# A change to a kernel

A Trainium2 kernel in Tile. Each change is traced through the code before it is run; then its result is given, and at the end why.

## The inputs

From the reference program:

~~~python
D_MODEL = 1024
BATCH = 1
SEQ = 1024
DEPTH = 2
GRID_W = 64
CTX_LEN = 256
N_MIXERS = 2
D_FF = 4 * D_MODEL
NORM_EPS = 1e-6
LRU_WIDTH = D_MODEL
LRU_HEADS = 4
LRU_BLOCK = LRU_WIDTH // LRU_HEADS
LRU_CONV = 4
LRU_CONV_LEFT = 2
LRU_C = 8.0
N_DIRS = 2
HYENA_ORDER = 2
HYENA_CONV = 3
HYENA_CONV_LEFT = 1
FILTER_BANDS = 16
FILTER_EMB = 1 + 2 * FILTER_BANDS
FILTER_HIDDEN = 64
FILTER_TARGET = 1e-2
FAST_DECAY_PCT = 0.3
SLOW_DECAY_PCT = 1.5
kernel_name = 'hybrid_rglru_hyena_diffusion_block'
~~~

The reference program's inputs, by name, type and shape:

~~~text
x: float32 [1, 1024, 1024]
c: float32 [1, 1024]
ctx: float32 [1, 256, 1024]
c_ctx: float32 [1024]
ada_w: float32 [2, 1024, 6144]
ada_b: float32 [2, 6144]
norm_g: float32 [2, 2, 1024]
mlp_w1: float32 [2, 1024, 4096]
mlp_w2: float32 [2, 4096, 1024]
lru_w_in: float32 [1, 1024, 2048]
lru_b_in: float32 [1, 2048]
lru_conv_w: float32 [1, 4, 1024]
lru_conv_b: float32 [1, 1024]
lru_w_a: float32 [1, 2, 4, 256, 256]
lru_b_a: float32 [1, 2, 4, 256]
lru_w_i: float32 [1, 2, 4, 256, 256]
lru_b_i: float32 [1, 2, 4, 256]
lru_lambda: float32 [1, 2, 1024]
lru_w_out: float32 [1, 1024, 1024]
lru_b_out: float32 [1, 1024]
hy_w_in: float32 [1, 1024, 3072]
hy_b_in: float32 [1, 3072]
hy_conv_w: float32 [1, 3, 3072]
hy_conv_b: float32 [1, 3072]
hy_fw1: float32 [1, 33, 64]
hy_fb1: float32 [1, 64]
hy_fw2: float32 [1, 64, 64]
hy_fb2: float32 [1, 64]
hy_fw3: float32 [1, 64, 64]
hy_fb3: float32 [1, 64]
hy_fw4: float32 [1, 64, 4096]
hy_freq: float32 [1, 64]
hy_skip: float32 [1, 2, 1024]
hy_w_out: float32 [1, 1024, 1024]
hy_b_out: float32 [1, 1024]
final_g: float32 [1024]
~~~

## The kernel

This version passes the check below. Parts that the changes do not touch are left out, as marked.

~~~python
import math
from contextlib import ExitStack
import concourse.bass as bass
import concourse.tile as tile
from concourse import mybir
from concourse._compat import with_exitstack
from concourse.masks import make_identity
F32 = mybir.dt.float32
F32R = mybir.dt.float32r
AF = mybir.ActivationFunctionType
ALU = mybir.AluOpType
PSUM = bass.MemoryType.PSUM
DRAM = bass.MemoryType.DRAM
P = 128
D = 1024
T = 1024
TC = 256
NT = 8
# ... lines 19 to 30 left out
FORD = list(range(1, 9)) + [0] + list(range(9, 16))
# ... lines 32 to 34 left out
def tile_block(ctx: ExitStack, tc: tile.TileContext, a, out, dbg=None):
# ... lines 36 to 40 left out
    misc = ctx.enter_context(tc.tile_pool(name="misc", bufs=1))
# ... lines 42 to 45 left out
    def nm(s):
        uid[0] += 1
        return f"{s}_{uid[0]}"
    def psum():
        return psp.tile([P, 512], F32, tag="ps", name=nm("ps"))
    def psum_st():
        return psa.tile([P, 512], F32, tag="st", name=nm("pst"))
# ... lines 53 to 59 left out
    def vcols(name, i, n):
        o, w = _OFF[name]
        return vec[:, o + i:o + i + n]
    ident = misc.tile([P, P], F32, name="ident")
    make_identity(nc, ident)
    onesr = misc.tile([P, P], F32R, name="ones")
    nc.vector.tensor_scalar(onesr, ident, 0.0, 1.0, op0=ALU.mult, op1=ALU.add)
    ones = onesr.bitcast(F32)
# ... lines 68 to 72 left out
    lsplit = [None, None]
    wp_ = [None]
    def open_w():
        st = ExitStack()
        wp = st.enter_context(tc.tile_pool(name=nm("wp"), bufs=3, reuse_waits="tile"))
        def load(ap, eng=nc.sync):
            raw = wp.tile([P, 1024], F32, tag="raw", name=nm("raw"), bufs=2)
            eng.dma_start(raw, ap)
            hi = wp.tile([P, 1024], F32R, tag="hi", name=nm("whi"))
# ... lines 82 to 85 left out
        wp_[0] = wp
# ... lines 87 to 89 left out
    def pin(ins):
        if pinned[0]:
            if pinned[0] is not True:
                tc.add_manual_dep(ins.ins, pinned[0], NOSYNC, reason="order")
            pinned[0] = ins.ins.name
        return ins
    def mm3(ps, wh, wl, rh, rl, start, stop):
        first = pin(nc.tensor.matmul(ps, wh, rh, start=start, stop=False))
        pin(nc.tensor.matmul(ps, wh, rl, start=False, stop=False))
        pin(nc.tensor.matmul(ps, wl, rh, start=False, stop=stop))
        return first
    def gemm(ps, w, off, rh, rl, ks, kt):
        for k in ks:
            o = off + k * P
            ins = mm3(ps, w[0][:, o:o + P], w[1][:, o:o + P], rh[k], rl[k], k == 0, k == kt - 1)
        return ins
    def gemm2(pp, w, off, rh, rl, kt):
        for k in range(kt):
            o = off + k * P
            wh, wl = w[0][:, o:o + P], w[1][:, o:o + P]
            for x, y, first, last in ((wh, rh, k == 0, False), (wh, rl, False, False), (wl, rh, False, k == kt - 1)):
                for c in range(2):
                    nc.tensor.matmul(pp[c], x, y[c][k], start=first, stop=last)
    cond = misc.tile([P, 2, 8], F32, name="cond")
    nc.scalar.activation(cond.rearrange("p a k -> p (a k)"), vcols("c", 0, 16), AF.Silu)
    mod = misc.tile([P, 2, 6, 8], F32, name="mod")
# ... lines 116 to 140 stand in the diff
        for k in range(NT):
            w = pool.tile([P, 512], F32, tag="adaw", name=nm("adaw"), bufs=2)
            c0 = j * D + h * 512
            nc.sync.dma_start(w, a["ada_w"][l, k * P:(k + 1) * P, c0:c0 + 512])
            s = cond[:, 0, k:k + 1]
            if k == 0:
                nc.vector.tensor_scalar(acc, w, s, None, op0=ALU.mult)
            else:
                nc.vector.scalar_tensor_tensor(acc, w, s, acc, op0=ALU.mult, op1=ALU.add)
        ps = psum_st()
        for t in range(4):
            nc.tensor.matmul(ps[:, t:t + 1], acc[:, t * P:(t + 1) * P], ones[:, 0:1], start=True, stop=True)
        nc.vector.tensor_tensor(mod[:, l, j, 4 * h:4 * h + 4], ps[:, 0:4], vcols("ada_b", 48 * l + 8 * j + 4 * h, 4), op=ALU.add)
    def norm_stats(pool, xs, n, keep, aside=False):
        acc = pool.tile([P, 512], F32, tag="nacc", name=nm("nacc"), bufs=2)[:, :n]
        for k in range(NT):
            norm_add(pool, acc, xs(k), k, aside)
        return norm_rms(pool, acc, n, keep)
    def norm_add(pool, acc, x, k, aside=False):
        sq = acc if k == 0 else pool.tile([P, 512], F32, tag="nsq", name=nm("nsq"), bufs=2)[:, :acc.shape[-1]]
# ... lines 161 to 166 left out
    def norm_rms(pool, acc, n, keep, pin=lambda ins: ins):
        nb = n // P
        ps = psum_st()
        for t in range(nb):
            pin(nc.tensor.matmul(ps[:, t:t + 1], acc[:, t * P:(t + 1) * P], ones[:, 0:1], start=True, stop=True))
        ms = pool.tile([P, 4], F32, tag="nms", name=nm("nms"), bufs=2)
        nc.vector.tensor_scalar(ms[:, :nb], ps[:, :nb], 1.0 / D, EPS, op0=ALU.mult, op1=ALU.add)
# ... lines 174 to 179 left out
        nc.vector.scalar_tensor_tensor(r[:, :nb], q[:, :nb], 1.5, r[:, :nb], op0=ALU.add, op1=ALU.mult)
        return r
    def norm_bcast(pool, r, n, bufs=2, pin=lambda ins: ins):
        nb = n // P
        dg = [pool.tile([P, 512], F32R, tag=t, name=nm("ndg"), bufs=bufs) for t in ("nt", "nu")]
        for t in range(nb):
            ts_ = slice(t * P, (t + 1) * P)
            nc.scalar.activation(dg[0][:, ts_], ident, AF.Identity, scale=r[:, t:t + 1])
            nc.vector.scalar_tensor_tensor(dg[1][:, ts_], ident, r[:, t:t + 1], dg[0][:, ts_].bitcast(F32), op0=ALU.mult, op1=ALU.subtract)
        rb = psum_rb()
        for t in range(2):
# ... lines 191 to 197 stand in the diff
            x = xs(k)
# ... lines 199 to 206 stand in the diff
            r = norm_stats(pool, lambda k: xs[k], n, pool) if r is None else r
            norm_apply(pool, lambda k: xs[k], r, n, scale, shift, uh, ul)
    scl = misc.tile([P, 4, 8], F32, name="scl")
    sclc = misc.tile([P, 8], F32, name="sclc")
    def make_scale(dst, g, sc):
        nc.vector.scalar_tensor_tensor(dst, sc, 1.0, g, op0=ALU.add, op1=ALU.mult)
    rn = misc.tile([P, 2, 8], F32, name="rn")
    def split(pool, tag, src, shape, bufs, hi_eng=None):
        h_ = pool.tile(shape, F32R, tag=tag + "h", name=nm(tag + "h"), bufs=bufs)
        if hi_eng == "v":
            nc.vector.tensor_copy(h_, src)
        else:
            nc.scalar.copy(h_, src)
        l_ = pool.tile(shape, F32R, tag=tag + "l", name=nm(tag + "l"), bufs=bufs)
        nc.vector.tensor_tensor(l_, src, h_.bitcast(F32), op=ALU.subtract)
        return h_, l_
    def filter_pos(fp):
        pos = fp.tile([66, 512], F32, tag="pos", name="pos")
        nc.sync.dma_start(pos, a["pos"])
# ... lines 226 to 238 left out
            s = fp.tile([P, 512], F32, tag="fs", name=nm("fs"), bufs=2)
# ... lines 240 to 249 left out
    def filter_mat(fp, h):
        lo, up = h[0:64], h[64:128]
        hh = fp.tile([P, 1024], F32, tag="hh", name="hh")
        nc.sync.dma_start(hh[0:64, 512:1024], up)
        nc.sync.dma_start(hh[64:128, 0:511], lo[:, 1:512])
        nc.sync.dma_start(hh[64:128, 1023:1024], lo[:, 0:1])
        nc.scalar.copy(hh[0:64, 0:512], lo)
        nc.vector.tensor_copy(hh[64:128, 511:1023], up)
        hpr = fp.tile([P, 2048], F32R, tag="hp", name="hp")
        hp = hpr.bitcast(F32).rearrange("p (g j t) -> p g j t", g=16, j=4)
        nc.gpsimd.memset(hp, 0.0)
        for half in range(2):
            src = hh[64 * half:64 * half + 64]
            if half:
                src = src[:, ::-1]
            src = src.rearrange("p (t m j g) -> p g m j t", t=16, m=2, j=4, g=8)
            dst = hp.rearrange("p (g m) j t -> p g m j t", m=2)[64 * half:64 * half + 64]
            for m in range(2):
                for j in range(4):
                    eng = nc.scalar.copy if j % 2 else nc.vector.tensor_copy
                    eng(dst[:, :, m, j, 16 * half:16 * half + 16], src[:, :, m, j, :])
        hph = fp.tile([P, 2048], F32R, tag="hph", name="hph")
        for q in range(4):
            cs = slice(512 * q, 512 * q + 512)
            nc.scalar.copy(hph[:, cs], hpr[:, cs].bitcast(F32))
            nc.gpsimd.tensor_tensor(hpr[:, cs], hpr[:, cs].bitcast(F32), hph[:, cs].bitcast(F32), op=ALU.subtract)
        for n, t in enumerate((hph, hpr)):
            nc.sync.dma_start(hpd[:, :, n].rearrange("g p c -> p g c"), t.bitcast(F32).rearrange("p (g c) -> p g c", g=16))
    def filters(fp):
        LAG = 2
        st = {}
        steps = [(u, g) for u in (0, 2, 1, 3) for g in list(range(1, 16)) + [0]]
        mf = fp.tile([P, 2, P], F32, name="mf")
        nc.sync.dma_start(mf, a["mf"])
        tpos = fp.tile([P, 16], F32, name="tpos")
        nc.sync.dma_start(tpos, a["tpos"])
        def fetch(u):
            w = fp.tile([P, 2, 512], F32R, tag="w4", name=nm("w4"), bufs=2)
            raw = fp.tile([P, 512], F32, tag="fe", name=nm("w4r"), bufs=2)
# ... lines 289 to 296 left out
        def head(i):
# ... lines 298 to 301 left out
            if g == 1:
                if u in (0, 1):
                    st["decay"] = fp.tile([P, 512], F32, tag="decay", name=nm("decay"), bufs=1)
                    nc.sync.dma_start(st["decay"], a["decay"][:, u * 512:(u + 1) * 512])
                st["acc", u] = fp.tile([P, 512], F32, tag="facc", name=nm("facc"), bufs=2)
            if g == 8 and i + 9 < len(steps):
                fetch(steps[i + 9][0])
            hp, w4, acc = st["hp"], st["w4", u], st["acc", u]
# ... lines 310 to 323 left out
        def tail(i):
# ... lines 325 to 330 left out
            if g == 0:
                acc = st["acc", u]
# ... lines 333 to 351 left out
        return [[pool.tile([P, n], F32, tag=f"x{c}{k}", name=nm("xl"), bufs=1) for k in range(NT)] for c, n in ((0, 512), (1, 512), (2, TC))]
# ... lines 353 to 356 left out
    TOKENS = ("B00 U00 A00 X10 S00 Z01 U01 A01 X11 S01 "
# ... lines 358 to 360 left out
    def lru(load, open_x, npool, close_n):
        su = ExitStack()
        ups = [su.enter_context(tc.tile_pool(name=f"lu{c}", bufs=1, reuse_waits="tile")) for c in range(3)]
        up = su.enter_context(tc.tile_pool(name="lu", bufs=1, reuse_waits="tile"))
        def utile(s_, c, dt=F32R):
            return ups[c].tile([P, 512], dt, tag=f"u{s_}{c}", name=nm("u"), bufs=8)
        with ExitStack() as st:
            uh, ul = [None] * 3, [None] * 3
            for c in range(2):
                uh[c], ul[c] = ([utile(s_, c) for _ in range(NT)] for s_ in "hl")
            both = [utile("", 2) for _ in range(NT)]
            uh[2], ul[2] = [t[:, :TC] for t in both], [t[:, TC:] for t in both]
            xt = x_tiles(npool)
            with ExitStack() as fst:
                fs = fst.enter_context(tc.tile_pool(name="fs", bufs=1, reuse_waits="tile"))
                first = ada_first(fs, wp_[0])
                h = filter_pos(fs)
# ... lines 378 to 380 left out
                make_scale(scl[:, 0], vcols("norm_g", 0, 8), mod[:, 0, 1])
                make_scale(sclc, vcols("norm_g", 0, 8), modc[:, 1])
                w0 = [load(a["lru_w_in"][m]) for m in (8, 9, 0)]
                for c in (1, 2):
                    x_load(xt, c)
                with tc.high_priority():
# ... lines 387 to 393 stand in the diff
            lam = vcols("lru_lambda", 0, 16)
            nc.scalar.activation(sv[0], lam, AF.Abs)
            nc.scalar.activation(sv[0], sv[0], AF.Exp, scale=-1.0)
            nc.vector.tensor_scalar(sv[1], sv[0], 2.0, None, op0=ALU.add)
            nc.vector.reciprocal(sv[1], sv[1])
# ... lines 399 to 401 left out
            for q in (17, 15, 13, 11, 9, 7, 5, 3, 1):
                nc.vector.tensor_tensor(sv[3], sv[3], sv[2], op=ALU.mult)
                nc.vector.tensor_scalar(sv[3], sv[3], 1.0 / q, None, op0=ALU.add)
            nc.vector.tensor_tensor(sv[3], sv[3], sv[1], op=ALU.mult)
            nc.vector.tensor_scalar(sv[2], lam, -1.0, 0.0, op0=ALU.mult, op1=ALU.max)
            nc.vector.scalar_tensor_tensor(sv[3], sv[3], 2.0, sv[2], op0=ALU.mult, op1=ALU.add)
            nc.vector.tensor_scalar(sp8[:, 0], sv[3], 4.0, None, op0=ALU.mult)
            nc.vector.tensor_scalar(sp8[:, 1], sv[3], -8.0, None, op0=ALU.mult)
            lt = st.enter_context(tc.tile_pool(name="lt", bufs=1, reuse_waits="tile"))
            for tag, dt, w, n in (("hf", F32, T, 1), ("T", F32, T + TC, 2), ("xl2", F32R, T + TC, 1), ("I", F32, T + TC, 2), ("R", F32, T + TC, 2),
                                  ("z", F32, T + TC, 1), ("xc", F32, T + TC, 3), ("g", F32, T, 2)):
                lt.tile([P, w], dt, tag=tag, name=nm(tag), bufs=n)
            lx = st.enter_context(tc.tile_pool(name="lx", bufs=1, side="right", reuse_waits="tile"))
            def conv(eng, dst, z, dt, w):
                zv = z.rearrange("p (r w) -> p r w", w=w)
                ov = dst.rearrange("p (r w) -> p r w", w=w)
                nc.scalar.activation(dst, z, AF.Identity, scale=vcol("lru_conv_w", 16 + dt), bias=vcol("lru_conv_b", dt))
                for tap_, so, si in ((0, slice(2, w), slice(0, w - 2)), (1, slice(1, w), slice(0, w - 1)),
                                     (3, slice(0, w - 1), slice(1, w))):
# ... lines 421 to 437 stand in the diff
                x_ = lt.tile([P, T + TC], F32, tag="xc", name=nm("xc"), bufs=3)
                with tc.high_priority():
                    conv(nc.vector, x_[:, T:], z[:, T:], dt, TC)
                    conv(nc.vector, x_[:, :T], z[:, :T], dt, 64)
# ... lines 442 to 448 stand in the diff
                zz = [lt.tile([P, T + TC], F32, tag=t, name=nm("z"), bufs=n) for t, n in (("z", 1), ("xc", 3))]
                g = lt.tile([P, T], F32, tag="g", name=nm("g"), bufs=2)
                GT[0, 0] = g
                for c in range(3):
                    n = 3 if c < 2 else 2
                    pp = [psum() for _ in range(n)]
                    pp = [p if c < 2 else p[:, :TC] for p in pp]
                    for k in range(NT):
                        for i in range(n):
                            gemm(pp[i], w0[i], 0, uh[c], ul[c], [k], NT)
                    for i in range(2):
                        nc.scalar.activation(zz[i][:, cols[c]], pp[i], AF.Identity, bias=vcol("lru_b_in", 8 + i))
                    if c < 2:
# ... lines 462 to 477 stand in the diff
                ins = nc.scalar.activation(*args, **kw)
                if alast[0]:
                    tc.add_manual_dep(ins.ins, alast[0], NOSYNC, reason="order")
                alast[0] = ins.ins.name
            def U(h, m):
# ... lines 483 to 488 stand in the diff
                    for ai in range(2):
                        tag = ("R", "I")[ai] if dt < 7 else (("xc", "z"), ("xc", "xl2"))[e][ai]
                        r = lt.tile([P, T + TC], F32, tag=tag, name=nm("r"), bufs={"z": 1, "xl2": 1, "xc": 3}.get(tag, 2))
                        b = vcol(("lru_b_a", "lru_b_i")[ai], 8 * e + dt)
                        for c in range(3):
                            if c < 2:
                                p = psum()
                            else:
                                if pcx is None:
                                    pcx = psum()
                                p = pcx[:, ai * TC:(ai + 1) * TC]
                            xh = [XC[h, k][1][:, cols[c]] for k in range(2)]
                            xl = [XC[h, k][2][:, cols[c]] for k in range(2)]
# ... lines 502 to 508 stand in the diff
                dt = 2 * h + m
                rs_ = RW[h, m]
                ws = []
                for e in range(2):
                    W = lt.tile([P, T + TC], F32, tag="T", name=nm("T"), bufs=2)
                    table(W, rs_[e][0], AF.Tanh, scale=sp8[:, 0, 8 * e + dt:8 * e + dt + 1])
                    ws.append(W)
                for e in range(2):
                    table(rs_[e][0], rs_[e][0], AF.Exp, scale=sp8[:, 1, 8 * e + dt:8 * e + dt + 1])
                for e in range(2):
                    (R, I), W = rs_[e], ws[e]
# ... lines 520 to 526 stand in the diff
                dt = 2 * h + m
                rs_, ws = RW.pop((h, m))
                for e in range(2):
                    table(ws[e], ws[e], AF.Sqrt, scale=-1.0)
                (R, I), W = rs_[0], ws[0]
                nc.vector.tensor_tensor(I, I, W, op=ALU.mult)
                nc.vector.tensor_tensor_scan(W[:, T:], R[:, T:], I[:, T:], 0.0, op0=ALU.mult, op1=ALU.add)
                hf = lt.tile([P, T], F32, tag="hf", name=nm("hf"), bufs=1)
                nc.vector.tensor_tensor_scan(hf, R[:, :T], I[:, :T], W[:, T + TC - 1:T + TC], op0=ALU.mult, op1=ALU.add)
                (R, I), W = rs_[1], ws[1]
                (nc.gpsimd if dt < 6 else nc.vector).tensor_tensor(I, I, W, op=ALU.mult)
                nc.vector.tensor_tensor_scan(W[:, ::-1], R[:, ::-1], I[:, ::-1], 0.0, op0=ALU.mult, op1=ALU.add)
                (nc.gpsimd if dt < 6 else nc.vector).tensor_tensor(hf, hf, W[:, :T], op=ALU.add)
                tap("h", hf, dt)
                (nc.gpsimd if dt < 6 else nc.vector).tensor_tensor(hf, hf, GT[h, m], op=ALU.mult)
                tap("y0", hf, dt)
                (nc.sync if dt < 6 else nc.gpsimd).dma_start(yd[dt], hf)
            yh, yl = [[], []], [[], []]
            def Y(k, c):
                y = utile("", 2, F32)
                (nc.sync if k < 6 else nc.gpsimd).dma_start(y, yd[k][:, cols[c]])
                h_, l_ = utile("h", c), utile("l", c)
                nc.scalar.copy(h_, y)
# ... lines 550 to 585 stand in the diff
            for k in late:
                nc.sync.dma_start(xs[k], a["xT"][k * P:(k + 1) * P])
        if True:
            g1 = mod[:, 0, 2]
            gb = gate_bias(g1, "lru_b_out")
            with tc.high_priority():
                for k in late:
                    nc.scalar.activation(xs[k], xs[k], AF.Identity, bias=gb[:, k:k + 1])
            def upd(m, c, ps):
                x = xs[m][:, cols[c]]
                nc.vector.scalar_tensor_tensor(x, ps, g1[:, m:m + 1], x, op0=ALU.mult, op1=ALU.add)
            for m in late:
                w = load(a["lru_w_out"][m], eng=nc.gpsimd if late.index(m) >= 2 else nc.sync)
                if m == late[-1]:
                    ps = psum()
                    gemm(ps, w, 0, yh[0], yl[0], range(6), 6)
                    upd(m, 0, ps)
                    continue
                pp = [psum(), psum()]
                gemm2(pp, w, 0, yh, yl, 6)
                for c in range(2):
                    upd(m, c, pp[c])
# ... lines 608 to 612 left out
            acc = nrm[0].tile([P, 512], F32, tag="nacc", name=nm("nacc"), bufs=2)
# ... lines 614 to 634 left out
        nc.vector.tensor_tensor(gb, g1, vcols(bname, 0, 8), op=ALU.mult)
        return gb
    def in_gemm(load, wap, n, uh, ul, use, first=3):
        ws = [load(wap(m)) for m in range(first)]
        for c in range(2):
            for m in range(first):
                ps = psum()
                for k in range(NT):
                    i0 = gemm(ps, ws[m], 0, uh[c], ul[c], [k], NT)
                    if c == 0 and (m, k) >= (first - 1, 2):
                        tc.add_manual_dep(i0.ins, spread[0].ins.name, NOSYNC, reason="order")
                use(m, c, ps)
        for m in range(first, n):
            w = load(wap(m))
            pp = [psum(), psum()]
# ... lines 650 to 652 left out
    def mlp(load, l, xs, r0, ada_step, fin=None, normed=lambda: None, hook=lambda: None):
        with ExitStack() as st:
            uh, ul = [None, None], [None, None]
            for c in (1, 0):
                if c == 0:
                    hp = st.enter_context(tc.tile_pool(name=nm("mh"), bufs=1, reuse_waits="tile"))
                up = st.enter_context(tc.tile_pool(name=nm("mu"), bufs=8, reuse_waits="tile"))
                uh[c], ul[c] = ([up.tile([P, 512], F32R, tag=f"u{s_}{c}", name=nm("u")) for _ in range(NT)] for s_ in "hl")
# ... lines 661 to 664 left out
            for fb in range(8):
                hh = [[None] * 4, [None] * 4]
                hl = [[None] * 4, [None] * 4]
# ... lines 668 to 673 left out
                    l_ = hp.tile([P, 512], F32R, tag="hl", name=nm("hl"), bufs=8)
# ... lines 675 to 686 left out
                def w2(q, mm, rnd):
                    pp = [psum() for c in rnd]
# ... lines 689 to 691 left out
                ws = {}
# ... lines 693 to 724 left out
    def hyena(load, xs, close_x, close_w, reopen_x, reopen_w):
        vst, bst = ExitStack(), ExitStack()
        units = [(0, 0), (0, 1), (1, 0), (1, 1)]
        cp = [None]
        with ExitStack() as st2:
            uh, ul = [None, None], [None, None]
            for c in range(2):
                up = st2.enter_context(tc.tile_pool(name=nm("hu"), bufs=8, reuse_waits="tile"))
                uh[c], ul[c] = ([up.tile([P, 512], F32R, tag="u" + s_, name=nm("u")) for _ in range(NT)] for s_ in "hl")
            if True:
                for c in range(2):
                    norm_split(nrm[0], [x[:, c * 512:(c + 1) * 512] for x in xs], 512, scl[:, 2], mod[:, 1, 0], uh[c], ul[c])
            gb = gate_bias(mod[:, 1, 2], "hy_b_out")
            for k in range(NT):
# ... lines 739 to 742 left out
            bp = bst.enter_context(tc.tile_pool(name="hb", bufs=1, side="right", reuse_waits="tile"))
            m1 = bp.tile([P, 2, P], F32, name="m1")
            nc.sync.dma_start(m1, a["m1"])
            V, X1, BIG = [None, None], [None, None], {}
            def vtile():
                return vp.tile([P, 8, 512], F32, tag="v", name=nm("v"))
            def s1(u, g):
                o, c = units[u]
                if g == 0 and u != 1:
                    BIG[u] = (cp[0] if u % 2 else xb).tile([P, 16, 512], F32, tag="big", name=nm("big"), bufs=1)
                for m in range(2):
                    ps = psum()
                    pin(nc.tensor.matmul(ps, m1[:, m], V[c][:, g], start=True, stop=True))
# ... lines 756 to 762 stand in the diff
            nc.vector.tensor_copy(cw[:, 3], vcols("hy_conv_b", 0, 24))
            for k in range(4):
                for o in range(2):
                    nc.vector.tensor_tensor(cw[:, k, 8 * o:8 * o + 8], cw[:, k, 8 * o:8 * o + 8], rn[:, o], op=ALU.mult)
            zp = st2.enter_context(tc.tile_pool(name="hz", bufs=1, reuse_waits="tile"))
            zt = {}
            def row(m):
                return m if m < 8 else (m + 8 if m < 16 else m - 8)
            def use(m, c, ps):
                cs = slice(c * 512, (c + 1) * 512)
                z = zp.tile([P, 512], F32, tag="z", name=nm("z"), bufs=2)
                r = row(m)
                nc.scalar.activation(z, ps, AF.Identity, bias=vcol("hy_b_in", r))
# ... lines 776 to 780 left out
                nc.vector.tensor_scalar(zo[:, cs], z, cw[:, 1, r:r + 1], cw[:, 3, r:r + 1], op0=ALU.mult, op1=ALU.add)
                nc.vector.scalar_tensor_tensor(ov[:, :, 1:], zv[:, :, :63], cw[:, 0, r:r + 1], ov[:, :, 1:], op0=ALU.mult, op1=ALU.add)
                nc.vector.scalar_tensor_tensor(ov[:, :, :63], zv[:, :, 1:], cw[:, 2, r:r + 1], ov[:, :, :63], op0=ALU.mult, op1=ALU.add)
# ... lines 784 to 788 left out
            def finish(m):
# ... lines 790 to 803 left out
                for g4 in range(2):
                    pt = psum()
                    for gg in range(4):
                        nc.tensor.transpose(pt[:, gg * P:(gg + 1) * P], src[:, 4 * g4 + gg], ident)
                    nc.scalar.copy(dst[c][:, 4 * g4:4 * g4 + 4, o:o + P], pt.rearrange("p (g d) -> p g d", g=4))
            order = list(range(15)) + list(range(16, 24)) + [15]
            in_gemm(load, lambda i: a["hy_w_in"][row(order[i])], 24, uh, ul, lambda i, c, ps: use(order[i], c, ps))
            for m in fin[-3:]:
                finish(m)
        close_w()
        with ExitStack() as st:
# ... lines 815 to 847 stand in the diff
                if o == 0:
                    if g == 0:
                        V[c] = vtile()
                    nc.vector.tensor_tensor(V[c][:, g], po, X1[c][:, g], op=ALU.mult)
                else:
                    nc.scalar.copy(V[c][:, g], po)
# ... lines 854 to 873 stand in the diff
                nc.vector.tensor_tensor(t2[lo], ps[up], kk[lo], op=ALU.mult)
                nc.vector.scalar_tensor_tensor(t2[up], ps[lo], -1.0, kk[lo], op0=ALU.mult, op1=ALU.mult)
                if f == 0:
# ... lines 877 to 899 stand in the diff
                Y[ct // 4].append(t)
                nc.sync.dma_start(t, x2d[ct])
            def back(ct):
                c, j = ct // 4, ct % 4
                yt = Y[c][j]
                xv = yt.rearrange("p (t g) -> p g t", g=8)
                for g4 in range(2):
                    pt = psum()
                    for gg in range(4):
                        pin(nc.tensor.transpose(pt[:, gg * P:(gg + 1) * P], V[c][:, 4 * g4 + gg, j * P:(j + 1) * P], ident))
                    nc.vector.tensor_tensor(xv[:, 4 * g4:4 * g4 + 4], pt.rearrange("p (g t) -> p g t", g=4),
                                            xv[:, 4 * g4:4 * g4 + 4], op=ALU.mult)
# ... lines 912 to 919 stand in the diff
                if i < 64:
                    if f == 0:
                        assert not side
                        if u == 3:
# ... lines 924 to 933 left out
                        ns, f0 = len(side), (0 if u == 0 else LAG + 1)
                    if i in late:
                        late[i]()
                    ys[i] = fstep(u, f)
                    while len(side) > ns - min(ns, -(-ns * (f - f0 + 1) // (13 - f0))):
                        side.pop(0)()
                if i >= LAG:
                    bstep((i - LAG) // 16, (i - LAG) % 16, ys.pop(i - LAG))
# ... lines 942 to 949 left out
        with ExitStack() as st:
# ... lines 951 to 955 left out
            yh, yl = [[], []], [[], []]
            last = [None]
            def ysplit(ct, th):
                y = Y[ct // 4][ct % 4][:, th * 512:(th + 1) * 512]
                h_ = yp[ct // 4].tile([P, 512], F32R, tag="yh", name=nm("yh"))
                l_ = yl0[:, 2 * ct + th] if ct < 4 else yp[1].tile([P, 512], F32R, tag="yl", name=nm("yl"))
# ... lines 962 to 969 left out
            ws = [load(a["hy_w_out"][0, 0])]
# ... lines 971 to 977 left out
            for m in range(NT):
                if m % 2 == 0 and m:
                    ws.append(load(a["hy_w_out"][0, m // 2]))
                pp = [psum(), psum()]
# ... lines 982 to 1018 left out
    def open_n():
        nst[0] = ExitStack()
        nrm[0] = nst[0].enter_context(tc.tile_pool(name=nm("nrm"), bufs=1, side="right", reuse_waits="tile"))
    def reopen_x():
        xst[0] = ExitStack()
        return xst[0].enter_context(tc.tile_pool(name=nm("xb"), bufs=1, side="right", reuse_waits="tile"))
    def reopen_w():
        wst[0], load = open_w()
        nrm[0] = wst[0].enter_context(tc.tile_pool(name=nm("nrm"), bufs=1, reuse_waits="tile"))
        nrm[0].tile([P, 8], F32, tag="shift", name=nm("shift"))
# ... lines 1029 to 1045 left out
    with ExitStack() as st:
        adap = st.enter_context(tc.tile_pool(name="adap", bufs=1, reuse_waits="tile"))
        ffst, todo = ExitStack(), []
        def normed():
            nst[0].close()
            todo.extend(filters(ffst.enter_context(tc.tile_pool(name="ff", bufs=1, side="right", reuse_waits="tile"))))
# ... lines 1052 to 1066 left out
    with ExitStack() as st:
        op = st.enter_context(tc.tile_pool(name="fo", bufs=1, reuse_waits="tile"))
        acc, rbs = {}, {}
        def fin0(m, o, n):
            c = o // 512
            if m == 0:
                acc[c] = nrm[0].tile([P, 512], F32, tag="nacc", name=nm("nacc"), bufs=2)
# ... lines 1074 to 1085 left out
def _consts():
# ... lines 1087 to 1091 left out
    t2 = 32 * (gm & 1) + 8 * (q >> 1) + (gm >> 1)
# ... lines 1093 to 1097 left out
    m2 = np.zeros((16, P, P))
    mi = np.zeros((16, P, P))
# ... lines 1100 to 1113 left out
    m2[0][:, 96:128] = np.where(r == 1, -s1, 0)
    mi[0][0:32] = np.where(r == 0, 2 * c0, 0).T
    mi[0][64:96] = np.where(r == 0, -2 * s0, 0).T
    mi[0][0] = np.where(rp == 0, 1.0, 0)
    mi[0][64] = np.where(rp == 0, alt, 0)
    mi[0][32:64] = np.where(r == 1, 2 * c1, 0).T
    mi[0][96:128] = np.where(r == 1, -2 * s1, 0).T
    mi /= N
    m2 = np.concatenate([-m2[:, :, :64], m2[:, :, 64:], m2[:, :, :64]], 2)
    mi[:, :64] *= -1
    def coef(t1, sc):
        an = 2 * np.pi * (np.outer(t1, np.arange(16)) % 32) / 32
        c = sc * np.stack([np.cos(an), -np.sin(an)], 1)
        c[:, 0, 0] = 1
        c[:, 1, 0] = (-1.0) ** t1
        return c.reshape(len(t1), 32)
    c1_, d1_ = coef(np.arange(32), 1.0), coef(np.arange(16), 2.0)
    m1 = np.zeros((2, 16, 8, 4, 32))
    md = np.zeros((2, 4, 32, 16, 8))
    mf = np.zeros((2, 4, 32, 4, 32))
    for j in range(4):
        for m in range(2):
            m1[m, :, 4 * m + j, j, :] = c1_[:16]
# ... lines 1137 to 1145 stand in the diff
    f32 = np.float32
    L = T
    t = np.linspace(0.0, 1.0, L, dtype=f32)[:, None]
    w = f32(2.0 * math.pi / L) * np.arange(L, dtype=f32)[:, None]
    bands = np.linspace(1e-4, 15, 16, dtype=f32)
    pos = np.concatenate([t, np.cos(bands * w), -np.sin(bands * w)], -1).astype(f32)
    back = (L - np.arange(L)) % L
    pos2 = np.ascontiguousarray(np.concatenate([pos[:512].T, pos[512:].T], 0))
    deltas = np.abs(np.linspace(math.log(1e-2) / 1.5, math.log(1e-2) / 0.3, D, dtype=f32))
# ... lines 1155 to 1161 stand in the diff
    def col(v):
        return np.asarray(v).reshape(-1, P).T
    def rep(v):
        v = np.asarray(v).reshape(64, 1)
        return np.concatenate([v, v], 0)
# ... lines 1167 to 1173 left out
    A["ada_w"] = np.ascontiguousarray(i["ada_w"])
# ... lines 1175 to 1230 left out
~~~

## The check

Each version is built for the chip and then run in the instruction-level simulator with its race detector on. The run must end, and the outputs must be finite and agree with the reference within bounds. A version can fail by a data race, a semaphore race, a deadlock, NaN or inf, wrong values, a read of memory that it has not written, or a refusal by the build. The simulator fills memory that was never written with NaN and refuses most reads of bytes that still belong to an earlier tile. Tile gives a tile its slot at its first write; tiles of one tag take their slots in the order in which the code first writes them, while other ready work may be reordered; a deadlock over slots is found when the kernel is built. The race detector takes semaphore waits and drains, with what follows from them, as order. Queue order serves between TensorE's matmuls and transposes, except in the row-tile case below; on another engine it does not order a compute instruction's write after an earlier compute instruction's read, whatever the distance. It also counts as data races, when nothing orders them, two engines on one PSUM bank and 32-partition quadrant, reads included; two matmuls from different row tiles of one tiling mode into one bank and quadrant; and two Pool instructions in which different Q7 cores both read or both write the same 16 partitions, the cores being counted from each operand's start partition. A wait on an engine's compute instruction covers its earlier compute instructions. Most reads of SBUF or PSUM bytes last written under another tensor's name are refused, padding included.

## Change 1, to the kernel above

~~~diff
--- before.py
+++ after.py
@@ -116,25 +116,33 @@
     modc = misc.tile([P, 2, 8], F32, name="modc")
     def ada_first(pool, wpool):
         pp = {}
+        ws = {}
         def step(j, k):
             tag = ("raw", "hi", "lo", "hi", "lo", "raw", "hi", "lo")[k]
             w = wpool.tile([P, 1024], F32R if tag != "raw" else F32, tag=tag, name=nm("afw"), bufs=2 if tag == "raw" else 3)
-            w = w.bitcast(F32) if tag != "raw" else w
+            ws[k] = w = w.bitcast(F32) if tag != "raw" else w
             nc.sync.dma_start(w, a["ada_w"][0, k * P:(k + 1) * P, j * D:(j + 1) * D])
             if k == 0:
-                pp[j] = [psum(), psum()]
-            for h in range(2):
-                nc.tensor.matmul(pp[j][h][0:2, :], cond[:, :, k], w[:, h * 512:(h + 1) * 512], start=(k == 0), stop=(k == NT - 1))
+                pp[j] = psum()
+            if k % 2 == 0:
+                return
+            for i in (0, 1):
+                for h in range(2):
+                    r = 64 * i + 32 * h
+                    nc.tensor.matmul(pp[j][r:r + 2, :], cond[:, :, k - 1 + i], ws[k - 1 + i][:, h * 512:(h + 1) * 512], start=(k == 1), stop=(k == NT - 1))
             if k == NT - 1:
+                row = pool.tile([P, 512], F32, tag="acc", name=nm("arow"), bufs=1)
+                for r in (0, 32, 64, 96):
+                    (nc.scalar.copy if r % 64 else nc.vector.tensor_copy)(row[r:r + 2], pp[j][r:r + 2])
                 pt = psum()
-                for h in range(2):
-                    row = pool.tile([P, 512], F32, tag="acc", name=nm("arow"), bufs=1)[0:2]
-                    nc.scalar.copy(row, pp[j][h][0:2, :])
+                for r in (0, 32, 64, 96):
                     for t in range(4):
-                        nc.tensor.transpose(pt[:, 8 * h + 2 * t:8 * h + 2 * t + 2], row[:, t * P:(t + 1) * P], ident[0:2, 0:2])
-                pv = pt[:, 0:16].rearrange("p (t a) -> p t a", a=2)
-                nc.vector.tensor_tensor(mod[:, 0, j], pv[:, :, 0], vcols("ada_b", 8 * j, 8), op=ALU.add)
-                nc.vector.tensor_tensor(modc[:, j], pv[:, :, 1], vcols("ada_b", 8 * j, 8), op=ALU.add)
+                        o = r // 4 + 2 * t
+                        nc.tensor.matmul(pt[:, o:o + 2], row[r:r + 2, t * P:(t + 1) * P], ident[r:r + 2, r:r + 2], start=True, stop=True)
+                pv = pt[:, 0:32].rearrange("p (i t a) -> p i t a", i=2, a=2)
+                for m_, n in ((mod[:, 0, j], 0), (modc[:, j], 1)):
+                    nc.vector.tensor_tensor(m_, pv[:, 0, :, n], vcols("ada_b", 8 * j, 8), op=ALU.add)
+                    nc.vector.tensor_tensor(m_, pv[:, 1, :, n], m_, op=ALU.add)
         return [lambda j=j, k=k: step(j, k) for j in range(2) for k in range(NT)]
     def ada_half(pool, l, j, h):
         acc = pool.tile([P, 512], F32, tag="acc", name=nm("acc"), bufs=1)
@@ -191,7 +199,7 @@
             spread[0] = pin(nc.tensor.matmul(rb[:, :n], onesr, dg[t][:, :n], start=t == 0, stop=t == 1))
         return rb[:, :n]
     spread = [None]
-    applied = [None, None]
+    applied, rounded = [None, None], [None]
     def norm_apply(pool, xs, r, n, scale, shift, uh, ul, inplace=False):
         rb = r if r.shape[-1] == n else norm_bcast(pool, r, n, 1 if inplace else 2)
         for k in range(NT):
@@ -199,8 +207,11 @@
             t = x if inplace else pool.tile([P, 512], F32, tag="nt", name=nm("nt"), bufs=2)
             nc.vector.tensor_tensor(t, x, rb, op=ALU.mult)
             u = x if inplace else pool.tile([P, 512], F32, tag="nu", name=nm("nu"), bufs=2)
-            nc.scalar.activation(u, t, AF.Identity, scale=scale[:, k:k + 1], bias=shift[:, k:k + 1])
-            nc.scalar.copy(uh[k], u)
+            if inplace and k % 4 == 1:
+                nc.vector.tensor_scalar(u, t, scale[:, k:k + 1], shift[:, k:k + 1], op0=ALU.mult, op1=ALU.add)
+            else:
+                nc.scalar.activation(u, t, AF.Identity, scale=scale[:, k:k + 1], bias=shift[:, k:k + 1])
+            rounded[0] = nc.scalar.copy(uh[k], u)
             applied[k % 2] = (nc.vector if k % 2 else nc.gpsimd).tensor_tensor(ul[k], u, uh[k].bitcast(F32), op=ALU.subtract)
     def norm_split(pool, xs, n, scale, shift, uh, ul, r=None):
         with tc.high_priority():
@@ -387,7 +398,8 @@
                     for c, n in ((0, 512), (1, 512), (2, TC)):
                         r = norm_stats(npool, lambda k: xt[c][k], n, npool)
                         norm_apply(npool, lambda k: xt[c][k], r, n, scl[:, 0] if c < 2 else sclc, mod[:, 0, 0] if c < 2 else modc[:, 0], uh[c], ul[c], True)
-                filter_mat(fs, h)
+                with tc.issue_after(rounded[0].ins), tc.issue_after(applied[0].ins), tc.issue_after(applied[1].ins):
+                    filter_mat(fs, h)
             close_n()
             sp8 = up.tile([P, 2, 16], F32, name="sp8")
             sv = [up.tile([P, 16], F32, tag=f"sv{i}", name=f"sv{i}") for i in range(4)]
@@ -421,17 +433,19 @@
                     eng.scalar_tensor_tensor(ov[:, :, so], zv[:, :, si], vcol("lru_conv_w", 8 * tap_ + dt),
                                                    ov[:, :, so], op0=ALU.mult, op1=ALU.add)
             XC, GT = {}, {}
+            mixed = [None]
             cols = (slice(0, 512), slice(512, T), slice(T, T + TC))
             def X(h, m):
                 dt = 2 * h + m
                 w = load(a["lru_w_in"][8 + dt])
+                estep(lsplit[1])
                 z = lt.tile([P, T + TC], F32, tag="z", name=nm("z"), bufs=1)
                 for c in (2, 0, 1):
                     ps = psum()
                     p = ps if c < 2 else ps[:, :TC]
-                    gemm(p, w, 0, uh[c], ul[c], range(NT), NT)
+                    last = gemm(p, w, 0, uh[c], ul[c], range(NT), NT)
                     nc.scalar.activation(z[:, cols[c]], p, AF.Identity, bias=vcol("lru_b_in", 8 + dt))
-                    estep()
+                efin(last)
                 mix(h, m, z)
             def mix(h, m, z):
                 dt = 2 * h + m
@@ -442,7 +456,7 @@
                     xh = lx.tile([P, T + TC], F32R, tag="xh", name=nm("xh"), bufs=3)
                     nc.scalar.copy(xh, x_)
                     xl = (lt if dt % 3 == 2 else lx).tile([P, T + TC], F32R, tag="xl2" if dt % 3 == 2 else "xl", name=nm("xl"), bufs=1 if dt % 3 == 2 else 2)
-                    nc.vector.tensor_tensor(xl, x_, xh.bitcast(F32), op=ALU.subtract)
+                    mixed[0] = nc.vector.tensor_tensor(xl, x_, xh.bitcast(F32), op=ALU.subtract)
                 tap("xl", x_[:, :T], dt)
                 XC[h, m] = (x_, xh, xl)
             def B(h, m):
@@ -462,16 +476,16 @@
                         table(g[:, cols[c]], pp[2], AF.Gelu_apprx_tanh, bias=vcol("lru_b_in", 0))
                 for i in range(2):
                     mix(0, i, zz[i])
-                estep()
+                estep(mixed[0])
             def Z(h, m):
                 dt = 2 * h + m
                 w = load(a["lru_w_in"][dt])
+                estep(lsplit[1])
                 g = lt.tile([P, T], F32, tag="g", name=nm("g"), bufs=2)
                 for c in range(2):
                     ps = psum()
                     gemm(ps, w, 0, uh[c], ul[c], range(NT), NT)
                     table(g[:, cols[c]], ps, AF.Gelu_apprx_tanh, bias=vcol("lru_b_in", dt))
-                    estep()
                 GT[h, m] = g
             alast = [None]
             def table(*args, **kw):
@@ -483,6 +497,7 @@
                 dt = 2 * h + m
                 rs_ = []
                 w = load(a["lru_w_g"][h, m])
+                estep(lsplit[1])
                 for e in range(2):
                     pcx = None
                     tl = []
@@ -502,7 +517,6 @@
                             gemm(p, w, (e * 2 + ai) * 2 * P, xh, xl, range(2), 2)
                             table(r[:, cols[c]], p, AF.Sigmoid, bias=b)
                         tl.append(r)
-                        estep()
                     rs_.append(tl)
                 RW[h, m] = rs_
             def A(h, m):
@@ -520,7 +534,8 @@
                     nc.gpsimd.tensor_tensor(I, I, XC[h, m][0], op=ALU.mult)
                     nc.vector.scalar_tensor_tensor(W, R, 1.0, W, op0=ALU.add, op1=ALU.mult)
                     nc.scalar.activation(R, W, AF.Identity, scale=-1.0, bias=1.0)
-                    nc.vector.scalar_tensor_tensor(W, W, 2.0, W, op0=ALU.subtract, op1=ALU.mult)
+                    ins = nc.vector.scalar_tensor_tensor(W, W, 2.0, W, op0=ALU.subtract, op1=ALU.mult)
+                estep(ins)
                 RW[h, m] = rs_, ws
             RW = {}
             def S(h, m):
@@ -550,36 +565,46 @@
                 nc.vector.tensor_tensor(l_, y, h_.bitcast(F32), op=ALU.subtract)
                 yh[c].append(h_)
                 yl[c].append(l_)
-            eacc = {}
-            def E(j, k):
-                if k == 0:
-                    eacc[j] = lt.tile([P, T], F32, tag="hf", name=nm("eacc"), bufs=1)
-                acc = eacc[j]
-                w = wp_[0].tile([P, 1024], F32, tag="raw", name=nm("eraw"), bufs=2)
-                nc.sync.dma_start(w, a["ada_w"][0, k * P:(k + 1) * P, j * D:(j + 1) * D])
-                if k == 0:
-                    nc.vector.tensor_scalar(acc, w, cond[:, 0, k:k + 1], None, op0=ALU.mult)
-                else:
-                    nc.vector.scalar_tensor_tensor(acc, w, cond[:, 0, k:k + 1], acc, op0=ALU.mult, op1=ALU.add)
-                if k < NT - 1:
+            estate = [2, 0, 0, None, None]
+            def efetch():
+                j, h, q = estate[:3]
+                w = wp_[0].tile([P, 2, 512], F32, tag="raw", name=nm("eraw"), bufs=2)
+                nc.sync.dma_start(w, a["ada_w"][0, 2 * q * P:(2 * q + 2) * P, j * D + 512 * h:j * D + 512 * h + 512].rearrange("(k p) c -> p k c", k=2))
+                estate[4] = w
+            def estep(anchor):
+                j, h, q, acc, w = estate
+                if j > 4 or q > 3:
                     return
-                ps = psum_st()
-                for t in range(8):
-                    nc.tensor.matmul(ps[:, t:t + 1], acc[:, t * P:(t + 1) * P], ones[:, 0:1], start=True, stop=True)
-                nc.vector.tensor_tensor(mod[:, 0, j], ps[:, 0:8], vcols("ada_b", 8 * j, 8), op=ALU.add)
-                if j == 4:
+                if q == 0:
+                    estate[3] = acc = lt.tile([P, T], F32, tag="hf", name=nm("eacc"), bufs=1)
+                if w is None:
+                    efetch()
+                    w = estate[4]
+                with tc.issue_after(anchor.ins):
+                    for i in range(2):
+                        k = 2 * q + i
+                        if k == 0:
+                            nc.vector.tensor_scalar(acc[:, :512], w[:, i], cond[:, 0, k:k + 1], None, op0=ALU.mult)
+                        else:
+                            nc.vector.scalar_tensor_tensor(acc[:, :512], w[:, i], cond[:, 0, k:k + 1], acc[:, :512], op0=ALU.mult, op1=ALU.add)
+                estate[2:] = q + 1, acc, None
+                if q < 3:
+                    efetch()
+            def efin(anchor):
+                j, h, q, acc, w = estate
+                if q < 4:
+                    return
+                with tc.issue_after(anchor.ins):
+                    ps = psum_st()
+                    for t in range(4):
+                        nc.tensor.matmul(ps[:, t:t + 1], acc[:, t * P:(t + 1) * P], ones[:, 0:1], start=True, stop=True)
+                nc.vector.tensor_tensor(mod[:, 0, j, 4 * h:4 * h + 4], ps[:, 0:4], vcols("ada_b", 8 * j + 4 * h, 4), op=ALU.add)
+                if (j, h) == (4, 1):
                     make_scale(scl[:, 1], vcols("norm_g", 8, 8), mod[:, 0, 4])
-            etodo = [(2, k) for k in range(NT)]
-            def estep():
-                if etodo:
-                    E(*etodo.pop(0))
-            for i, tok in enumerate(TOKENS.split()):
-                if tok[0] == "S":
-                    while etodo:
-                        estep()
+                estate[:] = (j + h, 1 - h, 0, None, None)
+            for tok in TOKENS.split():
                 dict(B=B, X=X, Z=Z, U=U, A=A, S=S, Y=Y)[tok[0]](int(tok[1]), int(tok[2]))
-                if tok in ("S00", "S01"):
-                    etodo.extend((3 + int(tok[2]), k) for k in range(NT))
+            assert estate[:3] == [5, 0, 0]
         xs = open_x()
         late = [2, 3, 4, 5, 6, 7, 0, 1]
         with tc.high_priority():
@@ -756,7 +781,7 @@
                     e = bp.tile([P, 512], F32, tag="e", name=nm("e"), bufs=3)
                     nc.scalar.copy(e, ps)
                     b = prow(2 * g + m)
-                    nc.sync.dma_start(BIG[u][b:b + 29:4], e)
+                    (nc.scalar if cp[0] else nc.sync).dma_start(BIG[u][b:b + 29:4], e)
             cw = up.tile([P, 4, 24], F32, tag="cw", name="cw", bufs=1)
             for k in range(3):
                 nc.vector.tensor_copy(cw[:, k], vcols("hy_conv_w", 24 * k, 24))
@@ -815,33 +840,22 @@
             cp[0] = bst.enter_context(tc.tile_pool(name="hd", bufs=1, side="right", reuse_waits="tile"))
             cA = st.enter_context(tc.tile_pool(name="hca", bufs=1, reuse_waits="tile"))
             cpool = st.enter_context(tc.tile_pool(name="hcb", bufs=1, reuse_waits="tile"))
-            LAG = 2
-            E2 = 5
+            LAG = 3
             BIG[1] = cp[0].tile([P, 16, 512], F32, tag="big", name=nm("big"), bufs=1)
-            m2 = {}
-            for q in (0, 1, 3, 2):
-                m2[q] = [cA.tile([P, 4, P], F32R, name=f"m2{n}{q}") for n in "hl"]
-            for tag, dt, n in (("ah", F32R, 2), ("al", F32R, 2), ("kk", F32, 2), ("t1", F32, 2), ("t2", F32, 2), ("y", F32, LAG)):
-                cpool.tile([P, 512], dt, tag=tag, name=nm(tag), bufs=n)
-            mih = cpool.tile([P, 10, P], F32R, name="mih")
-            mil = cpool.tile([P, 10, P], F32R, name="mil")
-            mif = cpool.tile([P, 6, P], F32, name="mif")
+            m2 = [cA.tile([P, 4, 192], F32, name=f"m2{q}") for q in range(4)]
+            mi = [cA.tile([P, 4, P], F32, name=f"mi{q}") for q in range(4)]
+            for tag, n in (("kk", 3), ("t1", 3), ("t2", 3), ("y", LAG + 1)):
+                cpool.tile([P, 512], F32, tag=tag, name=nm(tag), bufs=n)
             md = cp[0].tile([P, 2, P], F32, name="md")
-            m2f = cA.tile([P, 16, P], F32, name="m2f")
-            nc.sync.dma_start(m2f, a["m2f"])
             def load_m2(q):
-                for n in range(2):
-                    nc.gpsimd.dma_start(m2[q][n], a["m2w"][n, :, 4 * q:4 * q + 4])
-            def load_mif(o):
-                nc.sync.dma_start(mif[:, o:o + 3], a["mif"][:, o:o + 3])
-            def load_mi(o):
-                for t, n in ((mih, 0), (mil, 1)):
-                    nc.gpsimd.dma_start(t[:, o:o + 5], a["mi"][n, :, o:o + 5])
+                nc.gpsimd.dma_start(m2[q], a["m2"][:, 4 * q:4 * q + 4])
+            def load_mi(q):
+                nc.gpsimd.dma_start(mi[q], a["mi"][:, 4 * q:4 * q + 4])
             def s2p(u, g):
                 o, c = units[u]
                 po = psum()
                 for m in range(2):
-                    e = cp[0].tile([P, 512], F32, tag="e2", name=nm("e2"), bufs=E2)
+                    e = cp[0].tile([P, 512], F32, tag="e2", name=nm("e2"), bufs=6)
                     b = prow(2 * g + m)
                     nc.sync.dma_start(e, BIG[u][b:b + 29:4])
                     pin(nc.tensor.matmul(po, md[:, m], e, start=(m == 0), stop=(m == 1)))
@@ -854,20 +868,17 @@
             def fstep(u, j):
                 o, c = units[u]
                 f = FORD[j]
-                ft = cA.tile([P, 512], F32, tag="ft", name=nm("ft"), bufs=3)
+                ft = cA.tile([P, 512], F32, tag="ft", name=nm("ft"), bufs=8)
                 nc.sync.dma_start(ft, fd[u, f])
-                ah = cpool.tile([P, 512], F32R, tag="ah", name=nm("ah"), bufs=2)
-                al = cpool.tile([P, 512], F32R, tag="al", name=nm("al"), bufs=2)
-                nc.scalar.copy(ah, BIG[u][:, f])
-                (nc.gpsimd if j % 2 else nc.vector).tensor_tensor(al, BIG[u][:, f], ah.bitcast(F32), op=ALU.subtract)
+                w = m2[j // 4][:, j % 4]
                 pk = psum()
-                pin(nc.tensor.matmul(pk, m2f[:, f], ft, start=True, stop=True))
-                kk = cpool.tile([P, 512], F32, tag="kk", name=nm("kk"), bufs=2)
+                pin(nc.tensor.matmul(pk, w[:, 64:192], ft, start=True, stop=True))
+                kk = cpool.tile([P, 512], F32, tag="kk", name=nm("kk"), bufs=3)
                 nc.scalar.copy(kk, pk)
                 ps = psum()
-                mm3(ps, m2[j // 4][0][:, j % 4], m2[j // 4][1][:, j % 4], ah, al, True, True)
-                t1 = cpool.tile([P, 512], F32, tag="t1", name=nm("t1"), bufs=2)
-                t2 = cpool.tile([P, 512], F32, tag="t2", name=nm("t2"), bufs=2)
+                pin(nc.tensor.matmul(ps, w[:, 0:128], BIG[u][:, f], start=True, stop=True))
+                t1 = cpool.tile([P, 512], F32, tag="t1", name=nm("t1"), bufs=3)
+                t2 = cpool.tile([P, 512], F32, tag="t2", name=nm("t2"), bufs=3)
                 lo, up = slice(0, 64), slice(64, 128)
                 nc.vector.tensor_tensor(t1[lo], ps[lo], kk[up], op=ALU.mult)
                 nc.vector.tensor_tensor(t1[up], ps[up], kk[up], op=ALU.mult)
@@ -877,23 +888,12 @@
                     nc.vector.tensor_copy(t1[64:65], t2[0:1])
                     nc.vector.memset(t2[0:1], 0.0)
                     nc.vector.memset(t2[64:65], 0.0)
-                mid = 3 <= j < 13
-                y = cpool.tile([P, 512], F32R if mid else F32, tag="y", name=nm("y"), bufs=LAG)
-                if not mid:
-                    nc.vector.tensor_tensor(y, t1, t2, op=ALU.add)
-                    return y, None
-                nc.vector.tensor_tensor(t1, t1, t2, op=ALU.add)
-                yh = cpool.tile([P, 512], F32R, tag="yh", name=nm("yh"), bufs=LAG)
-                nc.scalar.copy(yh, t1)
-                yl = y
-                (nc.gpsimd if j % 2 else nc.vector).tensor_tensor(yl, t1, yh.bitcast(F32), op=ALU.subtract)
-                return yh, yl
+                y = cpool.tile([P, 512], F32, tag="y", name=nm("y"), bufs=LAG + 1)
+                nc.gpsimd.tensor_tensor(y, t1, t2, op=ALU.add)
+                return y
             def bstep(u, j, y):
                 ps = psum()
-                if y[1] is not None:
-                    mm3(ps, mih[:, j - 3], mil[:, j - 3], y[0], y[1], True, True)
-                else:
-                    pin(nc.tensor.matmul(ps, mif[:, j if j < 3 else j - 10], y[0], start=True, stop=True))
+                pin(nc.tensor.matmul(ps, mi[j // 4][:, j % 4], y, start=True, stop=True))
                 nc.scalar.copy(BIG[u][:, FORD[j]], ps)
             Y = [[], []]
             def gate(ct, t):
@@ -912,8 +912,10 @@
                 tap("v2", yt, ct)
             ys, side = {}, []
             load_m2(0)
-            late = {1: lambda: load_mif(0), 2: lambda: (nc.sync.dma_start(md, a["md"]), load_m2(1)), 3: lambda: load_mi(0),
-                    6: lambda: (load_m2(2), load_mi(5)), 9: lambda: (load_m2(3), load_mif(3))}
+            nc.sync.dma_start(md, a["md"])
+            load_mi(0)
+            late = {1: lambda: load_m2(1), 3: lambda: load_mi(1), 5: lambda: load_m2(2), 7: lambda: load_mi(2),
+                    9: lambda: load_m2(3), 11: lambda: load_mi(3)}
             pinned[0] = True
             for i in range(64 + LAG):
                 u, f = i // 16, i % 16
@@ -1137,9 +1139,6 @@
             md[m, j, :, :, 4 * m + j] = d1_.T
         mf[:, j, :, j, :] = c1_
     mf[1, 0, 16, 0, :] = c1_[0]
-    def two(m):
-        hi = (m.view(np.int32) & np.int32(-4096)).view(np.float32)
-        return np.stack([hi, m - hi], 0)
     def lay(m, w=P):
         m = m.reshape(-1, P, w).transpose(1, 0, 2)
         return np.ascontiguousarray(m.astype(np.float32))
@@ -1155,7 +1154,7 @@
     full = np.concatenate([t, t[back]], 0)
     tpos = np.ascontiguousarray(full.reshape(32, 2, 4, 8).transpose(3, 1, 2, 0).reshape(16, P).T)
     decay = np.ascontiguousarray(np.broadcast_to(-deltas, (P, D)))
-    return dict(m1=lay(m1), md=lay(md), mf=lay(mf), m2w=two(lay(m2[FORD][:, :, :P])), m2f=lay(m2[:, :, 64:]), mi=two(lay(mi[FORD[3:13]])), mif=lay(mi[FORD[:3] + FORD[13:]]), pos=pos2, tpos=tpos, decay=decay)
+    return dict(m1=lay(m1), md=lay(md), mf=lay(mf), m2=lay(m2[FORD], 192), mi=lay(mi[FORD]), pos=pos2, tpos=tpos, decay=decay)
 def _layout(i):
     import numpy as np
     A = {}
~~~

### Trace

**1. The hunks, in order.**
- `ada_first`: one PSUM tile `pp[j]` replaces two. Matmuls for k-1 and k are issued at odd k into partitions r = 0, 32, 64, 96. `row` becomes one [128,512] tile. The transposes become plain matmuls that read `row[r:r+2]` and write `pt[:, o:o+2]`. Two adds each go into `mod` and `modc`.
- `rounded` is added. `norm_apply` moves the affine to VectorE for in-place k%4==1.
- `filter_mat` is wrapped in three `issue_after` blocks.
- `X`, `B`, `Z`, `U`, `A`: `estep` and `efin` calls move and take anchors. `mixed` is new.
- `E` is replaced by `efetch`, `estep`, `efin`: tag "raw" as [P,2,512], tag "hf" as the accumulator, `psum_st()` columns 0:4.
- `s1`: the store into `BIG` uses the ScalarE queue once `cp[0]` exists.
- Hyena pools: LAG 3, fp32 `m2` and `mi` tiles, "kk", "t1", "t2" with 3 slots, "y" 4, "e2" 6, "ft" 8.
- `fstep` and `bstep`: single fp32 matmuls, with `y` added on GpSimd.
- New `late` table, and new constants `m2` and `mi`.

**2. Weight slots in `ada_first`.** Tags by k are raw, hi, lo, hi, lo, raw, hi, lo. The pairs held together are (raw,hi), (lo,hi), (lo,raw), (hi,lo). A pair never needs two slots of one tag, and "raw" has 2 slots and the others 3. Each pair is read within the step that loads its second member. No slot cycle arises in the printed lines.

**3. Accumulation in `pp[j]`.** At k=1, with `r = 64 * i + 32 * h`, the four matmuls go to partitions 0:2, 32:34, 64:66 and 96:98, each with `start=(k == 1)`. Question: does the second start clear the first group's bits? The Trainium skill, page "PSUM — Partial Sum Buffer", states that a first matmul clears only the bank on the quadrants it writes. Each group owns a quadrant, so the groups are independent. Steps k=3, 5, 7 add. i=0 gathers indices 0, 2, 4, 6 of the last axis of `cond` and i=1 gathers 1, 3, 5, 7. Both operands start at partition 0 with K=128, so the four matmuls differ only in column tile and share a row tile. Queue order serves here.

**4. Evacuation.** `r % 64` is 0 for r=0 and 64, which go to VectorE, and 32 for r=32 and 96, which go to ScalarE. The two engines read one bank on different quadrants, so they do not collide. Only `row[r:r+2]` is written, and only those partitions are read afterwards.

**5. Index check of `pt`.** `o = r // 4 + 2 * t` gives columns 0..7 for r=0, 8..15 for r=32, 16..23 for r=64 and 24..31 for r=96. The view `(i t a)` has i=2, t=8, a=2. i=0 covers r=0 and 32, the even-k partial for halves 0 and 1. i=1 covers the odd-k partial. The two adds give bias + even + odd, and all 32 columns are written. The arithmetic is right.

**6. Row tiles in `pt`.** The line is `nc.tensor.matmul(pt[:, o:o + 2], row[r:r + 2, t * P:(t + 1) * P], ident[r:r + 2, r:r + 2], start=True, stop=True)`. The stationary operand is [2,128] and the moving operand is [2,2], both starting at partition r. The Trainium skill, page "TensorE: Matmul & The Clock Gate", states that the row of the tile position follows the operands' start partition, and that small-K matmuls in distinct row groups run concurrently. So r=0, 32, 64, 96 are four row tiles of the same shape. Every output is `pt[:, ...]`, 128 partitions of one `psum()` tile of 512 fp32, which is one bank on all four quadrants.

Question: does anything order (r=0, t=3) before (r=32, t=0)? The r=32 matmul waits on the ScalarE copy into `row[32:34]`. That copy waits on the k=7 matmuls into `pp[j]`, which precede every `pt` write. The r=64 matmul waits on the VectorE copy into `row[64:66]`, with the same ancestry, and r=96 likewise. No wait follows from a `pt` matmul. The columns are disjoint, so no byte dependency exists, and two TensorE instructions under Tile get queue order only. The check does not accept queue order across row tiles, and it counts two such matmuls into one bank and quadrant as a race. The old transposes all read `row` and `ident[0:2, 0:2]` from partition 0, a single row tile, so this pairing is new. It occurs for j=0 on every schedule.

**7. `norm_apply` and `issue_after`.** `tensor_scalar` takes two fp32 [P,1] scalars with SBUF operands, in place when `inplace` holds. `rounded[0]` is a ScalarE instruction, `applied[0]` is GpSimd and `applied[1]` is VectorE, all set at k=6 and 7 of c=2. The edges point from `filter_mat` back to earlier traced work, and the norm chain reads nothing that `filter_mat` writes. No cycle forms there.

**8. The E state machine.** After `estep` with q<3, a prefetched "raw" tile holds one of two slots until the next `estep`. `load` cycles through the other slot, and in `X`, `Z` and `U` the consuming `estep` comes right after the load's split, so the held tile is released next. For the printed tokens: B00 runs q=0, U00 q=1, A00 q=2, X10 q=3 and then `efin`. S00 then takes "hf" after `acc` has been read by the four matmuls. Z01, U01, A01 and X11 repeat this for h=1 before S01. An S token inside an open group could deadlock on the single "hf" slot. The remaining tokens and the lines that set `lsplit` are left out, as is what the closing assert depends on. `acc[:, :512]` is written at k=0 and `efin` reads only columns 0:512.

**9. Hyena constants.** The concatenation has width 64+64+64 = 192. `w[:, 0:128]` equals the old `m2[FORD][:, :, :P]`. `w[:, 64:192]` equals the old `m2[:, :, 64:]` at f = FORD[j]. `mi[j // 4][:, j % 4]` is `mi[FORD[j]]`. `load_m2(1)` at i=1 precedes its use at j=4, and `load_m2(3)` at i=9 precedes j=12. `load_mi(3)` at i=11 precedes `bstep` j=12 at i=15. `load_mi(0)` and `md` are loaded before the loop.

**10. Hyena slots and engines.** At trip i, `y` tiles i-3..i are live, which is 4 = LAG+1. The GpSimd add reads and writes SBUF over all 128 partitions from partition 0. In "hca", 12 KiB + 8 KiB + 16 KiB = 36 KiB replaces 16 + 8 + 6 = 30 KiB. In "hcb", 13 slots of 2 KiB = 26 KiB replaces 28 + 13 = 41 KiB. "e2" gains 2 KiB, so the total falls by 7 KiB. A plain DMA from the ScalarE queue is legal. The lines that fill `side` are left out.

**11. Weighing.** The row-tile pairing of step 6 is certain and sits in `ada_first`, near the start of the run. A slot deadlock or the assert in step 8 would stop the build earlier, but the printed tokens are consistent. A refusal of the partition-96 operands is not shown by any printed line. The forecast is a data race between `pt` matmuls of different row tiles in one PSUM bank.

Verdict before the run: it fails with a data race (chance of passing: 10 in 100).

### Result

The version failed with a data race.

~~~text
PsumBankConflict: PSUM bank conflict (core 0): PE WRITE(ps_88_270) and the earlier PE WRITE(ps_88_270) both use PSUM bank 4, partitions 0-31, and nothing orders them: the earlier instruction is PE instruction #29 and engine PE is only synchronized with PE instructions through #25. PSUM collision: two Tensor Engine matmuls from different row tiles (stationary operands at SBUF partitions 0 and 32, tiling mode 32x128) write the same PSUM bank quadrant (partitions 0-127 and 0-127) without ordering. The PE array runs different row tiles of one tiling mode concurrently; on trn2 this is NRT error 1004 (PSUM_COLLISION) at 4 or more fp32 columns per matmul and silently wrong sums at 1-2 columns.
Prior Instruction I-274 :  PE Matmult out=[dt.float32@ps_88_270_set+6:[[512, 128], [1, 2]]] in=[dt.float32@ident_68_set:[[128, 2], [1, 2]], dt.float32@arow_87_265_set+384:[[512, 2], [1, 128]]] start_tensor_calc=True stop_tensor_calc=True tile_size=(32, 128) tile_position=(0, 0) 
Current Instruction I-275 :  PE Matmult wait:S[Activation_49]>=28 out=[dt.float32@ps_88_270_set+8:[[512, 128], [1, 2]]] in=[dt.float32@ident_68_set+4128:[[128, 2], [1, 2]], dt.float32@arow_87_265_set+16384:[[512, 2], [1, 128]]] start_tensor_calc=True stop_tensor_calc=True tile_size=(32, 128) tile_position=(32, 0) 
~~~

## Trying a fix

Step 6 found this fault: I-274 is its r=0, t=3 matmul and I-275 its r=32, t=0 one, writing `ps_88_270` columns 6 and 8 from tile positions (0, 0) and (32, 0). Zeroing `row` and contracting all 128 partitions leaves one row tile and needs no extra bank.

~~~diff
--- before.py
+++ after.py
@@ -133,4 +133,5 @@
             if k == NT - 1:
                 row = pool.tile([P, 512], F32, tag="acc", name=nm("arow"), bufs=1)
+                nc.vector.memset(row, 0.0)
                 for r in (0, 32, 64, 96):
                     (nc.scalar.copy if r % 64 else nc.vector.tensor_copy)(row[r:r + 2], pp[j][r:r + 2])
@@ -139,5 +140,5 @@
                     for t in range(4):
                         o = r // 4 + 2 * t
-                        nc.tensor.matmul(pt[:, o:o + 2], row[r:r + 2, t * P:(t + 1) * P], ident[r:r + 2, r:r + 2], start=True, stop=True)
+                        nc.tensor.matmul(pt[:, o:o + 2], row[:, t * P:(t + 1) * P], ident[:, r:r + 2], start=True, stop=True)
                 pv = pt[:, 0:32].rearrange("p (i t a) -> p i t a", i=2, a=2)
                 for m_, n in ((mod[:, 0, j], 0), (modc[:, j], 1)):
~~~

All sixteen `pt` matmuls now start at partition 0 with K=128, so queue order serves. The memset writes the partitions that the copies skip, so no NaN enters, and `ident[:, r:r + 2]` picks rows r and r+1 exactly as before. No tile or slot is added. The remaining risk is a fault later in the run, in the E machine or the hyena loop, that this early stop hid. Chance of passing: 80 in 100.

The patched version passed the check.

The run confirms that the patch cures the race in the simulator; the patched version was not run on a chip. The four-quadrant sums, the split copies and the two adds stay. It gives up the concurrency of the four row tiles, and the copies into `row` now wait for the memset. The risk that the forecast named, a later fault in the E machine or the hyena loop, did not show.

## Why change 1 failed

Different row tiles of one tiling mode may not write one PSUM bank and quadrant unordered: the Trainium skill, page "PSUM — Partial Sum Buffer", gives the rule, and the check states the same. Before the change, the transposes read `row` and `ident[0:2, 0:2]` from partition 0, a single row tile, so queue order sufficed. A chip could be harmed too: these matmuls write 2 columns, a width at which that page reports silently wrong sums (not run on a chip).

The trace in hindsight. Step 6 decided it. Step 8 rested on left-out tokens and the lines that set `lsplit`, step 10 on the lines that fill `side`, and step 11 left a refusal of partition-96 operands open. The failing version was built, so no slot deadlock, no failed assert and no such refusal by the build occurred. The patched version keeps `estep`, `efin`, the Hyena changes and the four-quadrant accumulation in `pp[j]`, and it passed, so the deciding conclusions of steps 3, 4 and 7 to 10 hold in the simulator.

To carry over. When a change makes small-K matmuls read their operands from different start partitions (0, 32, 64, 96), check whether their outputs share a PSUM bank and quadrant. Disjoint columns and TensorE queue order do not order different row tiles of one tiling mode.
